# A change to a kernel

A Trainium2 kernel in raw Bass. Each change is traced through the code before it is run; then its result is given, and at the end why.

## The inputs

From the reference program:

~~~python
D_MODEL = 2048
BATCH = 1
SEQ = 512
DEPTH = 1
DEC_BATCH = 8
DEC_SEQ = 1
PAST_LEN = 2048
PAGE_SIZE = 128
N_HEADS = 16
N_KV_HEADS = 2
HEAD_DIM = 64
GROUP = N_HEADS // N_KV_HEADS
ATTN_WIDTH = N_HEADS * HEAD_DIM
KV_WIDTH = N_KV_HEADS * HEAD_DIM
WINDOW = 128
BLOCK = WINDOW
ROPE_THETA = 10000.0
CONV_WIDTH = D_MODEL // 2
CONV_K = 3
D_FF = 5632
PLE_DIM = 256
RMS_EPS = 1e-6
IN_COLS = ATTN_WIDTH + 2 * KV_WIDTH + 3 * CONV_WIDTH + 2 * D_MODEL
kernel_name = "hybrid_swa_sink_shortconv_convffn_step"
_drawn_inputs = setup_inputs
def setup_inputs(seed: int = 0) -> dict:
    key = jax.random.key(seed)
    ks = jax.random.split(key, 26)
    f32 = jnp.float32
    def nrm(k, shape, scale=1.0):
        return jax.random.normal(k, shape, f32) * scale
    def gain(k):
        return 1.0 + 0.05 * jax.random.normal(k, (DEPTH, D_MODEL), f32)
    return {
        "x_prompt": nrm(ks[0], (BATCH, SEQ, D_MODEL)),
        "x_sample": nrm(ks[1], (DEC_BATCH, DEC_SEQ, D_MODEL)),
        "state_attn_k": nrm(ks[2], (DEPTH, DEC_BATCH, WINDOW, N_KV_HEADS, HEAD_DIM)),
        "state_attn_v": nrm(ks[3], (DEPTH, DEC_BATCH, WINDOW, N_KV_HEADS, HEAD_DIM)),
        "state_conv": nrm(ks[4], (DEPTH, DEC_BATCH, CONV_K - 1, CONV_WIDTH)),
        "state_ffn_conv": nrm(ks[5], (DEPTH, DEC_BATCH, CONV_K - 1, D_FF)),
        "p_prompt": nrm(ks[6], (DEPTH, BATCH, SEQ, PLE_DIM)),
        "p_sample": nrm(ks[7], (DEPTH, DEC_BATCH, DEC_SEQ, PLE_DIM)),
        "norm_mix_pre": gain(ks[8]),
        "norm_mix_post": gain(ks[9]),
        "norm_ffn_pre": gain(ks[10]),
        "norm_ffn_post": gain(ks[11]),
        "w_in": nrm(ks[12], (DEPTH, D_MODEL, IN_COLS), D_MODEL ** -0.5),
        "attn_sinks": nrm(ks[13], (DEPTH, N_HEADS), 0.5),
        "conv_w": nrm(ks[14], (DEPTH, CONV_K, CONV_WIDTH), CONV_K ** -0.5),
        "w_attn_branch": nrm(ks[15], (DEPTH, ATTN_WIDTH, D_MODEL), ATTN_WIDTH ** -0.5),
        "w_conv_branch": nrm(ks[16], (DEPTH, CONV_WIDTH, D_MODEL), CONV_WIDTH ** -0.5),
        "b_gate": nrm(ks[17], (DEPTH, 2, D_MODEL), 0.02),
        "w_o": nrm(ks[18], (DEPTH, D_MODEL, D_MODEL), D_MODEL ** -0.5),
        "w_ffn_up": nrm(ks[19], (DEPTH, D_MODEL, 2 * D_FF), D_MODEL ** -0.5),
        "ffn_conv_w": nrm(ks[20], (DEPTH, CONV_K, D_FF), CONV_K ** -0.5),
        "ffn_conv_b": nrm(ks[21], (DEPTH, D_FF), 0.02),
        "w_ffn_down": nrm(ks[22], (DEPTH, D_FF, D_MODEL), D_FF ** -0.5),
        "w_ple": nrm(ks[23], (DEPTH, PLE_DIM, D_MODEL), PLE_DIM ** -0.5),
        "w_ple_gate": nrm(ks[24], (DEPTH, D_MODEL, D_MODEL), D_MODEL ** -0.5),
    }
def setup_inputs(seed=0):
    import zlib
    import numpy as np
    out = dict(_drawn_inputs(seed))
    spreads = {}
    factors = {'attn_sinks': 8.0, 'b_gate': 8.0, 'ffn_conv_b': 5.062}
    for name, (base, spread) in spreads.items():
        noise = np.random.default_rng([zlib.crc32(name.encode()), seed]).standard_normal(out[name].shape)
        drawn = base * np.exp(spread * noise) if base else spread * noise
        out[name] = __import__('jax').numpy.asarray(drawn.astype(out[name].dtype))
    for name, factor in factors.items():
        out[name] = (out[name] * factor).astype(out[name].dtype)
    return out
~~~

## The kernel

This version passes the check below. Parts that the changes do not touch are left out, as marked.

~~~python
from contextlib import ExitStack
import concourse.bass as bass
from concourse import mybir
import numpy as np
P = 128
D = 2048
KD = D // P
TP, TS = 512, 8
T = TP + TS
HALF = T // 2
HD, NH, NKV, GRP = 64, 16, 2, 8
KA = NH * HD // P
FF = 5632
KF = FF // P
# ... lines 15 to 20 left out
KH = 8
U_Q, U_CONV, U_SIG = 2, 6, 18
U_O, N_O = 32, KD // 2
U_UP = U_O + KD // 2
U_DOWN = U_UP + KF
DOWN_NK = (8, 8, 6)
U_GATE = U_DOWN + 8 * 3
U_END = U_GATE + KD // 2
SETS = ((0, U_O, 8), (U_O, 8, 8), (U_UP, KF, 8),
        (U_DOWN, 8, 8), (U_DOWN + 8, 8, 8), (U_DOWN + 16, 8, 6), (U_GATE, 8, 8))
NBR = 2 * KD
PLAIN = (0, U_UP, U_GATE)
# ... lines 33 to 60 left out
def build(nc, sstream, x_in, p_in, chan_in, sinkp_in, sinks_in, cstate_in, fstate_in,
# ... lines 62 to 65 left out
    with ExitStack() as ctx:
# ... lines 67 to 75 left out
        HB = KH * HALF * 4
        r_raw4 = region(4 * HB)
        r_op = region(10 * HB)
        r_w = region((8 + 1) * KH * P * 4 + 2 * 4 * 4 * P * 4)
# ... lines 80 to 86 left out
        s_raw = [[sub(f"s_raw{i}{q}", [P, KH * P]) for q in range(4)] for i in range(2)]
        s_one = sub("s_one", [P, KH * P])
# ... lines 89 to 91 left out
        raw4 = at("raw4", [P, 4, KH, HALF], r_raw4)
# ... lines 93 to 98 left out
        o_hi = [at(f"o_hi{j}", [P, KH, HALF], hi_at(j), f32r) for j in range(7)]
        slot_lo = {n: at(f"lo_{n}", [P, KH, HALF], slot_at[n], f32r) for n in SLOTS}
        slot_raw = {n: raw4[:, i, :, :] if i < 4 else at(f"raw_{n}", [P, KH, HALF], slot_at[n])
# ... lines 102 to 148 left out
        assert o[0] <= r_g + KD * XB
        o[0] = o_w
        g_in = [sub(f"g_in{i}", [P, T]) for i in range(2)]
        ma_sb = sub("ma_sb", [P, T])
        assert o[0] <= r_g + KD * XB
        y_sb = at("y_sb", [P, KD, T], r_g)
        o[0] = r_g + 8 * XB
        fzb = [sub(f"fzb{i}", [P, T + 2]) for i in range(2)]
        fcv = sub("fcv", [P, T])
        ge = sub("ge", [P, T])
        g_half = [sub(f"g_half{i}", [P, HALF]) for i in range(2)]
        fo = [sub(f"fo{i}", [P, T]) for i in range(2)]
        assert o[0] <= r_g + KD * XB, (o[0] - r_g, KD * XB)
        o[0] = r_g
        d_sb = [sub(f"d_sb{i}", [P, 2, T]) for i in range(2)]
        pl_sb = [sub(f"pl_sb{i}", [P, 2, T]) for i in range(2)]
        xx_sb = [sub(f"xx_sb{i}", [P, 2, T]) for i in range(2)]
        assert o[0] <= r_g + KD * XB
        d_first = at("d_first", [P, 2, T], hi_at(6))
        pl_first = at("pl_first", [P, 2, T], hi_at(6) + 2 * XB)
        assert 4 * XB <= HB
        sq_h = at("sq_h", [P, 2, HALF], r_c)
        nv_s = at("nv_s", [P, T], r_c)
        o[0] = r_c
        ident = sub("ident", [P, P])
        rotm = sub("rotm", [P, P])
        sinkp = sub("sinkp", [P, NH])
        sinks = sub("sinks", [P, 1])
        cs_s = sub("cs_s", [P, KA, TS])
        o[0] = max(o[0], r_c + XB)
        chan = sub("chan", [P, NCHAN])
        ones = sub("ones", [P, P])
        rstd = sub("rstd", [P, T])
        sq_acc = at("sq_acc", [P, 2, HALF], o[0] - XB)
        fs_s = sub("fs_s", [P, KF, TS])
        ctail = sub("ctail", [P, KA, TS + 2])
        ftail = sub("ftail", [P, KF, TS + 2])
        small = sub("small", [P, 6, 8])
        table_out = sub("table_out", [P, 8])
        assert o[0] <= nc.sbuf_usable_end, (o[0], nc.sbuf_usable_end)
        def scratch(name, shape):
            return nc.dram_tensor(name, shape, f32, kind="Internal").ap()
        q_scr = scratch("q_scr", [P, KA, T])
        a_scr = scratch("a_scr", [P, KA, T])
        b_scr = scratch("b_scr", [P, KA, T])
        g_scr = scratch("g_scr", [KD, P, 2, T])
        x_scr = scratch("x_scr", [P, KD, T])
        x2_scr = scratch("x2_scr", [P, KD, T])
        ple_scr = scratch("ple_scr", [P, KD, T])
        f_scr = scratch("f_scr", [2, P, KF, HALF])
        pair = [ctx.enter_context(nc.psum_tensor(f"pair{i}", [P, 2, 512], f32)) for i in range(4)]
        bank = [pair[2][:, 0, :], pair[2][:, 1, :], pair[3][:, 0, :], pair[3][:, 1, :]]
        def both(i):
            return pair[i][:, :, 0:HALF]
        def two(ap):
            return ap.rearrange("p (h t) -> p h t", h=2)
        def set_of(u):
            return max(s for s, (u0, _, _) in enumerate(SETS) if u >= u0)
        def is_first(u):
            return u == SETS[set_of(u)][0]
        def is_last(u):
            return u == U_END - 1 or is_first(u + 1)
        def nk_of(u):
            return SETS[set_of(u)][2]
        def is_second(u):
# ... lines 214 to 231 stand in the diff
        BR_S = len(SPLIT)
        SPLIT += [("br", m, h) for m in range(NBR) for h in range(2)]
        SPLIT += split_of(range(U_O, U_UP))
        PLE_S = len(SPLIT)
        SPLIT += [("ple", i, 0) for i in range(NPH)]
        SPLIT += split_of(range(U_UP, U_END))
        place = {x: n for n, x in enumerate(SPLIT)}
        def s_of(u, j, h=0):
            return place[u, j, h]
        def used_by(n):
            u, j, h = SPLIT[n]
            if u == "br":
                return BR_H + 2 * j + h
            return PLE_H + j if u == "ple" else h_of(u, j, h)
        def split_src(n):
            u, j, h = SPLIT[n]
            if u == "br":
                r, q = R_BR + j // 4, j % 4
                return r, q, s_raw[r % 2][q][:, h * 4 * P:(h + 1) * 4 * P]
            if u == "ple":
                r, q = R_PLE, j // 2
                return r, q, s_raw[r % 2][q][:, (j % 2) * 4 * P:(j % 2 + 1) * 4 * P]
            return r_of(u), {0: 0, 3: 1, 6: 3}.get(j), w_src(u, j, h)
        def w_src(u, j, h):
            raw = s_raw[r_of(u) % 2]
            src = (raw[0], s_one, raw[0], raw[1], raw[2], raw[1], raw[3])[j]
            n = nk_of(u) // 2 * P
            return src[:, h * n:(h + 1) * n]
        def x_tile(k):
            return raw4[:, 0:2, k, :] if k < KH else raw4[:, 2:4, k - KH, :]
        HOLDS = [("11", "12", t2, "21", "4", b22, "6")
                 for t2, b22 in (("E", "A"), ("E", "A"), ("E", "A"), ("A", "E"), ("E", "A"),
                                 ("A", "E"), ("A", "E"))]
        def halves(s, h):
            kh = SETS[s][2] // 2
            return slice(h * kh, (h + 1) * kh)
        def raw_of(s, j):
            if s == S_GATE and j in (0, 3, 5):
                k0, half = {0: (0, 0), 3: (KH, 0), 5: (KH, 1)}[j]
                return y_sb[:, k0:k0 + KH, half * HALF:(half + 1) * HALF]
            return slot_raw[HOLDS[s][j]]
        def b12_of(s):
            return y_sb[:, 0:KH, HALF:T] if s == S_GATE else slot_raw["12"]
        def lo_of(s, j):
            return slot_lo[HOLDS[s][j]]
        def slot_free(eng, s, j):
            if s == 1:
                eng.wait_ge(v_used, BR_H + 2 * NBR)
            elif s:
                before = HOLDS[s - 1].index(HOLDS[s][j])
                eng.wait_ge(v_used, h_of(SETS[s][0] - 1, before, 1) + 1)
        def sem(name):
            return ctx.enter_context(nc.semaphore(name))
        chan_ready = sem("chan_ready")
        tab_ready = sem("tab_ready")
        p_ready = sem("p_ready")
        X_PARTS = ((0, 1), (1, 2), (2, 4), (4, 6), (6, 8), (8, 10), (10, 12), (12, 14), (14, 16))
        x_part = [sem(f"x_part{i}") for i in range(len(X_PARTS))]
        kv_first = sem("kv_first")
        bias_half = sem("bias_half")
        sq_ready = sem("sq_ready")
        sq_added = sem("sq_added")
        x_rdy = sem("x_rdy")
        kv_used = sem("kv_used")
        kv_out = sem("kv_out")
# ... lines 297 to 399 left out
        def _(sp):
            def load(r, parts=(2, 0, 1, 3)):
                nk = DOWN_NK[2] if r_of(U_DOWN + 16) <= r < r_of(U_GATE) else KH
                for q in parts:
                    if r - 2 == 0:
                        sp.wait_ge(kv_used, (8, 16, 8, 16)[q])
                    elif R_BR <= r - 2 < R_BR + NBR // 4:
                        sp.wait_ge(v_lo_rdy, s_of("br", 4 * (r - 2 - R_BR) + q, 1) + 1)
                    elif r - 2 == R_PLE:
                        sp.wait_ge(v_lo_rdy, PLE_S + 2 * q + 2)
                    elif r >= 2:
                        w, j = unit_of(r - 2), (5, 5, 4, 6)[q]
                        if w in PLAIN:
                            sp.wait_ge(v_used, h_of(w, 0) + (6, 14, 6, 14)[q])
                        elif in_fp32(w, j):
                            sp.wait_ge(v_used, h_of(w, j, 1) + 1)
                        else:
                            sp.wait_ge(v_lo_rdy, s_of(w, j, 1) + 1)
                    sp.dma_start(s_raw[r % 2][q][:, 0:nk * P], sstream[r, q, :, 0:nk * P])\
                      .then_inc(s_rdy[r % 2][q], 16)
            def kv_piece(q, a, b, done):
                c = slice(a % KH * P, (a % KH + b - a) * P)
                sp.dma_start(s_raw[0][q][:, c], sstream[0, q, :, c]).then_inc(done, 16)
            for i, (a, b) in enumerate(X_PARTS):
                sp.dma_start(x_raw[:, a:b, :], x_in[:, a:b, :]).then_inc(x_part[i], 16)
                for q in (a // KH, 2 + a // KH):
                    if i == 0:
                        kv_piece(q, 0, 2, kv_first)
                    elif i > 1:
                        kv_piece(q, a, b, s_rdy[0][q] if b % KH == 0 else x_part[i])
# ... lines 430 to 439 left out
            def h_store(u):
# ... lines 441 to 445 left out
                elif kind(u) == "B":
# ... lines 447 to 490 left out
            def x_piece(u, dram, n, slot):
                name, upper, half = PIECES[n]
                product_done(u, HOLDS[set_of(u)].index(slot))
                sp.dma_start(slot_raw[slot], dram[:, upper * KH:(upper + 1) * KH,
# ... lines 495 to 569 left out
            def gate_in(i):
                if i == 0:
                    sp.wait_ge(v_used, h_of(U_GATE - 1, 6, 1) + 1)
                if i == 1:
                    sp.wait_ge(v_used, h_of(U_GATE + 1, 5, 1) + 1)
                    sp.wait_ge(o_rdy, 14 * S_GATE + 2 * low_order(S_GATE).index(5) + 2)
                    sp.wait_ge(t4_done, 2 * S_GATE + 2)
# ... lines 577 to 599 left out
            load(r_of(U_GATE) + 2)
# ... lines 601 to 603 left out
            for i in range(1, 8):
                u = U_GATE + i
# ... lines 606 to 616 left out
        def _(pe):
            def quarter_of(k):
                return s_raw[0][k // KH], s_raw[0][2 + k // KH], slice(k % KH * P, (k % KH + 1) * P)
            def x_half(k, h):
                return raw4[:, 2 * (k // KH) + h, k % KH, :]
# ... lines 622 to 630 left out
            for k in range(KD):
# ... lines 632 to 634 left out
                for n, w in enumerate(quarter_of(k)[:2]):
                    if k == 0:
                        pe.wait_ge(kv_first, 32)
                    if k % KH == KH - 2:
                        pe.wait_ge(s_rdy[0][2 * n + k // KH], 16)
# ... lines 640 to 747 left out
            def banks_free(s, u, j, parity):
# ... lines 749 to 763 left out
                if isinstance(u, int) and u - 1 in PLAIN and j in (0, 3):
                    pe.wait_ge(c11_out if j == 0 else c22_out, u)
            def plain_unit(s):
                u, _, nk = SETS[s]
# ... lines 768 to 771 left out
                for k in range(nk * 2):
                    pe.wait_ge((h_rdy, None, h2_rdy, None, None, None, xn_rdy)[s],
                               (KD if s == S_GATE else 0) + k + 1)
                    for n, outs in enumerate((((0, 1), (1, 1)), ((0, 0), (1, 0)))):
                        q = 2 * n + k // KH
                        if k % KH == 0:
                            pe.wait_ge(s_rdy[r % 2][q], 16 * (r // 2 + 1))
                        for h in range(2):
                            src = (y_sb[:, k, h * HALF:(h + 1) * HALF] if s == S_GATE
                                   else x_half(k, h))
                            a, b = outs[h]
                            mm = pe.matmul(pair[a][:, b, 0:HALF],
                                           s_raw[r % 2][q][:, k % KH * P:(k % KH + 1) * P], src,
# ... lines 785 to 787 left out
            def raw_product(s, u, j, parity):
                nk = SETS[s][2]
# ... lines 790 to 794 left out
                for h in range(2):
# ... lines 796 to 803 left out
                    elif 3 <= s <= 5:
                        pe.wait_ge(f_in[{0: 0, 3: 2, 5: 3}[j]], 16 * (s - 2))
                    w = w_src(u, j, h)
                    for kk in range(kh):
                        k = h * kh + kk
                        if s == 1 and is_first(u) and j in (0, 3, 5):
                            pe.wait_ge(merged_ready, (k if j == 0 else KH + k) + 1)
# ... lines 811 to 814 left out
            def first_unit(s):
                if SETS[s][0] in PLAIN:
                    plain_unit(s)
                    return
                mixed_unit(s, SETS[s][0], 0)
            def mixed_unit(s, u, parity):
                for j in range(7):
                    if in_fp32(u, j):
                        raw_product(s, u, j, parity)
                    else:
                        split_product(s, u, j, parity, lambda h: (s_of(u, j, h) + 1, s_of(u, j, h) % 4))
            def second_unit(s):
                mixed_unit(s, SETS[s][0] + 1, 1)
            def split_product(s, u, j, parity, weights):
                nk = SETS[s][2]
# ... lines 830 to 833 left out
                for h in range(2):
                    pe.wait_ge(o_rdy, 14 * s + 2 * low_order(s).index(j) + h + 1)
# ... lines 836 to 845 left out
            def unit(s, u, parity, also={}):
                u0 = SETS[s][0]
                late = s_of(u0 + 2, 0) - 14 * (u0 + 2)
# ... lines 849 to 856 left out
            def units(s):
                u0, n, _ = SETS[s]
# ... lines 859 to 895 left out
            def branch_step(m, p, n):
                if isinstance(m, int) and m == 0:
                    pe.wait_ge(m_ready, 16)
                elif isinstance(m, int) and m == 1:
# ... lines 900 to 946 left out
            for s in range(2, S_GATE + 1):
                if s == S_GATE:
# ... lines 949 to 954 left out
        def _(act):
# ... lines 956 to 965 left out
            for i, (a, b) in enumerate(X_PARTS):
                act.wait_ge(x_part[i], 16 if i < 2 or b % KH == 0 else 48)
# ... lines 968 to 970 left out
                    if k >= 2:
                        act.wait_ge(sq_added, max(k - 2, 1))
                    nc.scalar.activation(sq_a[k % 2][:, :], x_raw[:, k, :], ACT.Square)\
                      .then_inc(sq_ready, 1)
            warm(ACT.Sqrt, 0)
            root(0)
            bias = chan[:, C_BGATE:C_BGATE + 2 * KD]
            nc.scalar.activation(bias, bias, ACT.Copy, scale=0.5).then_inc(bias_half, 1)
            warm(ACT.Exp, 1)
            def v_high(n):
                if n >= len(SPLIT):
                    return
                if n >= 4:
                    act.wait_ge(v_used, used_by(n - 4) + 1)
                u, j, h = SPLIT[n]
                r, q, src = split_src(n)
                if q is None:
                    act.wait_ge({1: s1_done, 2: s2_done, 4: s3_done, 5: s4_done}[j], 2 * (u - earlier(u)) + h + 1)
                else:
                    act.wait_ge(s_rdy[r % 2][q], 16 * (r // 2 + 1))
                width = src.shape[1]
                nc.scalar.activation(v_hi[:, n % 4, 0:width], src, ACT.Copy,
                                     scale=0.5 if u == "br" else 1.0).then_inc(v_hi_rdy, 1)
            def o_high(s, j):
                u0 = SETS[s][0]
                if s == 1 and j <= 4:
                    act.wait_ge(v_used, BR_H + (NBR if j < 4 else 2 * NBR))
                elif s == 2 and j == 0:
                    act.wait_ge(v_used, PLE_H + NPH)
                elif s:
                    act.wait_ge(v_used, h_of(u0 - 1, j, 1) + 1)
                if s == 2 and 1 <= j <= 4:
                    act.wait_ge(ple_stored[j - 1], 16)
                if s == 2 and j == 5:
                    act.wait_ge(sum_ready, 3)
                if s == S_GATE and j == 6:
                    act.wait_ge(y_stored[0], 32)
                for h in range(2):
                    if j in (1, 2, 4, 6):
                        act.wait_ge({1: t1_done, 2: t2_done, 4: t3_done, 6: t4_done}[j], 2 * s + h + 1)
                    elif 3 <= s <= 5:
                        act.wait_ge(f_in[{0: 0, 3: 2, 5: 3}[j]], 16 * (s - 2))
                    else:
                        act.wait_ge((h_rdy, merged_ready, h2_rdy, None, None, None, xn_rdy)[s],
                                    (KD if s == S_GATE else 0) + (4 * h + 4 if j == 0 else KH + 4 * h + 4))
                    nc.scalar.activation(o_hi[j][:, halves(s, h), :], raw_of(s, j)[:, halves(s, h), :],
                                         ACT.Copy).then_inc(o_hi_rdy, 1)
            def copied(u, j, dst, done):
                act.wait_ge(v_used, h_of(u, j, 1) + 1)
                a, b = ((0, u % 2), (1, 1), (0, u % 2))[j]
                nc.scalar.activation(dst, pair[a][:, b, 0:HALF], ACT.Copy).then_inc(done, 1)
            def first_unit(s, evac):
                u = SETS[s][0]
                nxt = s_of(u, 5)
                o_high(s, 5)
                evac(u, 0)
                evac(u, 3)
                o_high(s, 6)
                evac(u, 5)
                v_high(nxt)
                v_high(nxt + 1)
                v_high(nxt + 2)
                v_high(nxt + 3)
                evac(u, 9)
                o_high(s, 3)
                evac(u, 11)
# ... lines 1037 to 1043 stand in the diff
                                          (d22, (1, 0), c22_out), (d21, (0, 0), c21_out)):
                    if dst is not None:
                        nc.scalar.activation(dst, pair[a][:, b, 0:HALF], ACT.Copy).then_inc(done, 1)
            def second_unit(s, evac):
                u = SETS[s][0] + 1
                nxt = s_of(u + 1, 0)
# ... lines 1050 to 1061 stand in the diff
                v_high(now + 1)
                for i in range(14):
                    evac(u, i)
                    if i in (0, 1, 2):
                        o_high(s, (1, 2, 4)[i])
                    if i == 4:
                        v_high(now + 2)
                        v_high(now + 3)
                    if i in (6, 7):
                        v_high(now + i - 2)
                    if i >= 10:
                        v_high(nxt + i - 10)
            def unit(u, evac, ahead=14):
                n = s_of(u, 0)
                for i in range(14):
                    if (u, i // 2, i % 2) in place and s_of(u, i // 2, i % 2) + 4 < n + ahead:
                        v_high(s_of(u, i // 2, i % 2) + 4)
                    evac(u, i)
                    if u == U_GATE + 2 and i == 2:
                        o_high(S_GATE, 6)
            def by(s, evac, first=None, last=14):
                u0, n, _ = SETS[s]
                if u0 not in PLAIN:
                    first_unit(s, first or evac)
                second_unit(s, evac)
                for u in range(u0 + 2, u0 + n):
                    unit(u, evac, 16 if u == U_O - 1 else 18 if u == U_UP - 1 else 14 if u == u0 + n - 1 else 18)
            def sq_count(u, m):
                return 4 * (u - U_O) + m if u < U_UP else 1 + 4 * N_O + 4 * (u - U_DOWN - 16) + m
            def y_square(u, m):
                n = sq_count(u, m)
                if n >= 2:
                    act.wait_ge(sq_h_added, n)
                i = (u - U_O) if u < U_UP else (u - U_DOWN - 16)
                act.wait_ge((c11_out, c22_out, c12_out, c21_out)[m], u + 1)
                t, half = ((0, 0), (1, 1), (0, 1), (1, 0))[m]
                nc.scalar.activation(sq_h[:, (n if u < U_UP else n + 1) % 2, :],
                                     y_sb[:, 2 * i + t, half * HALF:(half + 1) * HALF],
                                     ACT.Square).then_inc(sq_h_rdy, 1)
            def y_evac(squares, copies):
                def evac(u, i):
                    n = (u - U_O) if u < U_UP else (u - U_DOWN) % 8
                    if u == U_DOWN + KH // 2 and i == 0:
                        act.wait_ge(f_stored[0], 32 * (KF // 2))
                        act.wait_ge(f_stored[1], 32 * (KF // 2))
                    if copies and i == (0 if is_first(u) else 1):
                        copied(u, 0, y_sb[:, 2 * n, 0:HALF], r1_out)
                    if copies and i == 3:
                        copied(u, 1, y_sb[:, 2 * n + 1, HALF:T], r5_out)
                    if copies and i == 5:
                        copied(u, 2, y_sb[:, 2 * n, HALF:T], r2_out)
                    if squares:
                        if i == 9:
                            y_square(u, 0)
                        if i == 11:
                            y_square(u, 1)
                        if i == 0 and not is_first(u):
                            y_square(u - 1, 2)
                        if i == 2 and not is_first(u):
                            y_square(u - 1, 3)
                return evac
            def p_high():
                act.wait_ge(p_ready, 16)
                for k in range(KP):
                    nc.scalar.activation(p_hi[:, k, :], p_raw[:, k, :], ACT.Copy).then_inc(p_split_hi, 1)
# ... lines 1127 to 1181 left out
            def h_evac(u, i):
# ... lines 1183 to 1186 left out
                if i == (0 if is_first(u) else 1):
# ... lines 1188 to 1229 left out
            v_high(BR_S + 2)
            v_high(BR_S + 3)
# ... lines 1232 to 1234 left out
            for m in range(NBR):
                if m + 2 < NBR:
                    v_high(BR_S + 2 * m + 4)
                    v_high(BR_S + 2 * m + 5)
# ... lines 1239 to 1260 left out
            for t in range(6):
                ple_evac(t)
                if t % 2 and t < 4:
                    v_high(PLE_S + 4 + t // 2)
            v_high(PLE_S + 6)
# ... lines 1266 to 1268 left out
            v_high(PLE_S + 7)
# ... lines 1270 to 1292 left out
            def up_evac(u, i):
# ... lines 1294 to 1298 left out
                if i == (0 if is_first(u) else 1):
# ... lines 1300 to 1325 left out
            y_square(U_GATE - 1, 2)
            y_square(U_GATE - 1, 3)
            root(3)
            warm(ACT.Sigmoid, 5)
            def d_of(u):
                return d_first if u == U_GATE else d_sb[u % 2]
# ... lines 1332 to 1336 left out
            def gate_evac(u, i):
                g = u - U_GATE
# ... lines 1339 to 1344 left out
                if i == (0 if is_first(u) else 1):
                    if g == 1:
                        act.wait_ge(x2_stored[0], 16)
                        act.wait_ge(o_rdy, 14 * S_GATE + 2)
                        act.wait_ge(t3_done, 2 * S_GATE + 2)
# ... lines 1350 to 1358 left out
            act.wait_ge(v_used, h_of(U_GATE - 1, 6, 1) + 1)
            d = d_first
            plain_unit(S_GATE, d[:, 0, 0:HALF], d[:, 0, HALF:T], d[:, 1, HALF:T], d[:, 1, 0:HALF])
            by(S_GATE, gate_evac)
# ... lines 1363 to 1365 left out
        def _(dve):
# ... lines 1367 to 1550 left out
            def v_low(n):
                if n >= len(SPLIT):
                    return
                dve.wait_ge(v_hi_rdy, n + 1)
                src = split_src(n)[2]
                width = src.shape[1]
                high = v_hi[:, n % 4, 0:width].bitcast(f32)
                if SPLIT[n][0] == "br":
                    ins = dve.scalar_tensor_tensor(out=v_lo[:, n % 4, 0:width], in0=src, scalar=0.5,
                                                   in1=high, op0=ALU.mult, op1=ALU.subtract)
                else:
                    ins = dve.tensor_tensor(v_lo[:, n % 4, 0:width], src, high, ALU.subtract)
                ins.then_inc(v_lo_rdy, 1)
# ... lines 1564 to 1569 left out
            def s1(u, h):
# ... lines 1571 to 1573 left out
                if u:
                    last = h if nk_of(u) == nk_of(u - 1) else 1
                    if is_second(u - 1) or is_first(u - 1) and u - 1 not in PLAIN:
                        dve.wait_ge(v_used, h_of(u - 1, 1, last) + 1)
                    if u - 1 not in PLAIN:
                        dve.wait_ge(s2_done, 2 * (u - 1 - earlier(u - 1)) + last + 1)
                dve.tensor_tensor(w_src(u, 1, h), quarter(u, 2, h), quarter(u, 3, h), ALU.add)\
                   .then_inc(s1_done, 1)
            def s3(u, h):
                if u >= U_END:
                    return
                loaded(u, 0)
                dve.tensor_tensor(quarter(u, 2, h), quarter(u, 0, h), quarter(u, 2, h), ALU.subtract)\
                   .then_inc(s3_done, 1)
            def s2(u, h):
                if u >= U_END:
                    return
                if in_fp32(u, 0):
                    dve.wait_ge(v_used, h_of(u, 0, h) + 1)
                dve.wait_ge(s1_done, 2 * (u - earlier(u)) + h + 1)
                dve.tensor_tensor(quarter(u, 0, h), w_src(u, 1, h), quarter(u, 0, h), ALU.subtract)\
                   .then_inc(s2_done, 1)
            def s4(u, h):
                loaded(u, 1)
                if in_fp32(u, 3):
                    dve.wait_ge(v_used, h_of(u, 3, h) + 1)
                dve.wait_ge(s2_done, 2 * (u - earlier(u)) + h + 1)
                dve.tensor_tensor(quarter(u, 1, h), quarter(u, 1, h), quarter(u, 0, h), ALU.subtract)\
                   .then_inc(s4_done, 1)
            def pieces(s, *ns):
                if 3 <= s <= 5:
                    for n in ns:
                        dve.wait_ge(f_in[n], 16 * (s - 2))
            def rows_done(u, k):
                dve.wait_ge(v_used, h_of(u, 0) + max(k - 1, 1))
            def t1(s, h):
                pieces(s, 0, 1)
                if s in (0, 2):
                    rows_done(SETS[s][0], 4 * h + 3)
                k = halves(s, h)
                dve.tensor_tensor(slot_raw["12"][:, k, :], b12_of(s)[:, k, :], raw_of(s, 0)[:, k, :],
                                  ALU.subtract).then_inc(t1_done, 1)
            def t2(s, h):
                pieces(s, 3)
                if h == 0:
                    slot_free(dve, s, 2)
                dve.wait_ge(t1_done, 2 * s + h + 1)
                k = halves(s, h)
                dve.tensor_tensor(raw_of(s, 2)[:, k, :], raw_of(s, 5)[:, k, :], raw_of(s, 1)[:, k, :],
                                  ALU.subtract).then_inc(t2_done, 1)
            def t3(s, h):
                if h == 0:
                    slot_free(dve, s, 4)
                dve.wait_ge(t2_done, 2 * s + h + 1)
                k = halves(s, h)
                dve.tensor_tensor(raw_of(s, 4)[:, k, :], raw_of(s, 2)[:, k, :], raw_of(s, 0)[:, k, :],
                                  ALU.subtract).then_inc(t3_done, 1)
            def t4(s, h):
                pieces(s, 2)
                if h == 0:
                    slot_free(dve, s, 6)
                k = halves(s, h)
                dve.tensor_tensor(raw_of(s, 6)[:, k, :], raw_of(s, 3)[:, k, :], raw_of(s, 2)[:, k, :],
                                  ALU.subtract).then_inc(t4_done, 1)
            def o_low(s, j):
                if s == S_GATE and j == 5:
                    slot_free(dve, s, 5)
                for h in range(2):
                    u = SETS[s][0]
                    if in_fp32(u + 1, j) and (s < S_GATE or j not in (0, 3, 5)):
# ... lines 1644 to 1649 stand in the diff
                                      o_hi[j][:, k, :].bitcast(f32), ALU.subtract).then_inc(o_rdy, 1)
            def both_halves(f, *a):
                f(*a, 0)
                f(*a, 1)
            def produced(u, j):
                dve.wait_ge(v_used, h_of(u, j, 1) + 1)
            def x_bank(u):
                return pair[0][:, u % 2, 0:HALF]
            y_bank, z_bank = pair[1][:, 0, 0:HALF], pair[1][:, 1, 0:HALF]
            def first_unit(s, evac):
                u = SETS[s][0]
                if s > 2:
                    both_halves(t1, s)
                both_halves(t2, s)
                evac(u, 0)
                both_halves(s2, u)
                evac(u, 1)
                now = s_of(u, 5)
                both_halves(t3, s)
                evac(u, 2)
                both_halves(t4, s)
                o_low(s, 5)
                evac(u, 5)
                s4(u, 0)
                v_low(now)
                s4(u, 1)
                v_low(now + 1)
                evac(u, 7)
                o_low(s, 6)
                v_low(now + 2)
                v_low(now + 3)
                evac(u, 9)
                both_halves(s1, u + 1)
                both_halves(s3, u + 1)
                evac(u, 11)
                o_low(s, 3)
                evac(u, 13)
            def plain_unit(s):
                u = SETS[s][0]
                both_halves(s1, u + 1)
                both_halves(s3, u + 1)
                both_halves(t1, s)
# ... lines 1692 to 1699 stand in the diff
                if u - 1 not in PLAIN:
                    now = s_of(u, 3)
                    v_low(now)
                    v_low(now + 1)
                    evac(u, 0)
                    both_halves(s2, u)
                    evac(u, 1)
                    o_low(s, 0)
                    both_halves(s4, u)
                    evac(u, 2)
                    v_low(now + 2)
                    v_low(now + 3)
                    evac(u, 3)
                    both_halves(s1, u + 1)
                    evac(u, 4)
                    o_low(s, 1)
                    evac(u, 5)
                    v_low(now + 4)
                    v_low(now + 5)
                    evac(u, 7)
                    o_low(s, 2)
                    both_halves(s3, u + 1)
                    evac(u, 9)
                    o_low(s, 4)
                    v_low(nxt)
                    v_low(nxt + 1)
                    evac(u, 11)
                    both_halves(s2, u + 1)
                    v_low(nxt + 2)
# ... lines 1729 to 1735 stand in the diff
                    if i in (0, 1):
                        s2(u, i)
                    if i in (2, 3):
                        s1(u + 1, i - 2)
                    if i in (6, 7):
# ... lines 1741 to 1748 stand in the diff
                        s2(u + 1, i - 11)
                evac(u, 13)
            def unit(u, evac, last):
                n = s_of(u, 0)
                ahead = 16 if u == U_O - 1 else 14 if last and u != U_UP - 1 else 18
                adds = set_of(u) in (4, 5)
                first = (1, 3, 5, 9) if adds else (9,)
                for i in range(14):
                    if i in first:
# ... lines 1758 to 1764 stand in the diff
                    if i in (8, 9) and u != U_O - 1 and u + 1 not in PLAIN:
                        s1(u + 1, i - 8)
                    if i in (10, 11) and u != U_O - 1 and u + 1 not in PLAIN:
                        s3(u + 1, i - 10)
                    if i in (12, 13) and not last:
                        s2(u + 1, i - 12)
                    if i not in first:
                        evac(u, i)
            def by(s, evac, first=None):
                u0, n, _ = SETS[s]
                if u0 in PLAIN:
                    plain_unit(s)
                else:
                    first_unit(s, first or evac)
                second_unit(s, evac)
                for u in range(u0 + 2, u0 + n):
                    unit(u, evac, u == u0 + n - 1)
            def sums(u, i, d11, d12, d22):
                if i == 7:
                    produced(u, 3)
                    dve.wait_ge(r1_out, u + 1 - earlier(u))
                    dve.tensor_tensor(d11, y_bank, d11, ALU.add).then_inc(c11_out, 1)
                if i == 9:
                    produced(u, 4)
                    dve.wait_ge(r5_out, u + 1 - earlier(u))
                    dve.tensor_tensor(d22, x_bank(u), d22, ALU.add).then_inc(c22_out, 1)
                if i == 11:
                    produced(u, 5)
                    dve.wait_ge(r2_out, u + 1 - earlier(u))
                    dve.tensor_tensor(d12, z_bank, d12, ALU.add).then_inc(c12_out, 1)
            def sq_count(u, m):
                return 4 * (u - U_O) + m if u < U_UP else 4 * N_O + 4 * (u - U_DOWN - 16) + m
            def add_square(u, m):
                n = sq_count(u, m)
                half = (0, 1, 1, 0)[m]
                dve.wait_ge(sq_h_rdy, n + 1)
                dve.wait_ge(sq_h_added, n + 1 if n < 4 * N_O else n + 2)
                dve.tensor_tensor(sq_acc[:, half, :], sq_acc[:, half, :], sq_h[:, n % 2, :], ALU.add)\
                   .then_inc(sq_h_added, 1)
            def y_evac(adds, squares=False):
                def evac(u, i):
                    n = (u - U_O) if u < U_UP else (u - U_DOWN) % 8
                    ta, tb = y_sb[:, 2 * n, :], y_sb[:, 2 * n + 1, :]
                    d11, d12, d21, d22 = ta[:, 0:HALF], ta[:, HALF:T], tb[:, 0:HALF], tb[:, HALF:T]
                    if adds and i == 1:
                        produced(u, 0)
                        dve.tensor_tensor(d11, x_bank(u), d11, ALU.add).then_inc(r1_out, 1)
                    if adds and i == (2 if is_first(u) else 3):
                        produced(u, 1)
                        dve.tensor_tensor(d22, z_bank, d22, ALU.add).then_inc(r5_out, 1)
                    if adds and i == 5:
                        produced(u, 2)
                        dve.tensor_tensor(d12, x_bank(u), d12, ALU.add).then_inc(r2_out, 1)
                    sums(u, i, d11, d12, d22)
                    if squares:
                        if i == 2 and not is_first(u):
                            add_square(u - 1, 2)
                        if i == 4 and not is_first(u):
                            add_square(u - 1, 3)
                        if i == 11:
                            add_square(u, 0)
                        if i == 13:
                            add_square(u, 1)
                    if i == 13:
                        produced(u, 6)
# ... lines 1830 to 1932 left out
            v_low(BR_S + 2)
            v_low(BR_S + 3)
            for m in range(NBR):
                branch(m)
                if m + 2 < NBR:
                    v_low(BR_S + 2 * m + 4)
                    v_low(BR_S + 2 * m + 5)
                if 4 <= m < 4 + KA:
                    br_low(1, m - 4)
                if m == KD + KH + 1:
                    dve.wait_ge(merged_ready, KH)
# ... lines 1944 to 1973 left out
            v_low(PLE_S + 4)
            invert(1)
            v_low(PLE_S + 5)
            dve.wait_ge(rstd_ready, 2)
            new_x(C_MIXPOST, 0, {3: lambda: v_low(PLE_S + 6), 10: lambda: v_low(PLE_S + 7)})
# ... lines 1979 to 2044 left out
            add_square(U_GATE - 1, 2)
            add_square(U_GATE - 1, 3)
# ... lines 2047 to 2050 left out
            def d_of(u):
                return d_first if u == U_GATE else d_sb[u % 2]
            def gate_mul(u, n):
                i = u - U_GATE
# ... lines 2055 to 2058 left out
            def gate_add(u, n):
                i = u - U_GATE
# ... lines 2061 to 2066 left out
            def gate_evac(u, i):
                d = d_of(u)
                if u > U_GATE:
                    muls, adds = ((6, 7), (10, 11)) if u == U_GATE + 1 else ((1, 2), (3, 6))
# ... lines 2071 to 2078 left out
            by(S_GATE, gate_evac)
# ... lines 2080 to 2131 left out
def kernel(**inputs):
# ... lines 2133 to 2142 left out
    def quads(w1, w2, k1, k2):
        nk, nt = len(k1), w1.shape[1] // P
        out = np.zeros((nt, 4, P, KH * P), f)
# ... lines 2146 to 2152 left out
    def branch(w):
        return w.reshape(KA, P, KD, P).transpose(2, 1, 0, 3).reshape(KD // 4, 4, P, KH * P)
    lower, upper = range(KH), range(KH, 2 * KH)
# ... lines 2156 to 2158 left out
    ple = wp.reshape(KP, P, 4, 4, P).transpose(2, 1, 3, 0, 4).reshape(1, 4, P, KH * P)
# ... lines 2160 to 2162 left out
    sparts = [quads(kvw[:, 0:P], kvw[:, P:2 * P], lower, upper), gates[0:U_Q], pairs_of(qw[:, pairs]),
              conv.reshape(-1, 4, P, KH * P), gates[U_Q:],
# ... lines 2165 to 2241 left out
~~~

## The check

Each version is built for the chip and then run in the instruction-level simulator with its race detector on. The run must end, and the outputs must be finite and agree with the reference within bounds. A version can fail by a data race, a semaphore race, a deadlock, NaN or inf, wrong values, a read of memory that it has not written, or a refusal by the build. The simulator fills memory that was never written with NaN and refuses most reads of bytes that still belong to an earlier tile. The race detector takes semaphore waits and drains, with what follows from them, as order. Queue order serves between TensorE's matmuls and transposes, except in the row-tile case below; on another engine it does not order a compute instruction's write after an earlier compute instruction's read, whatever the distance. It also counts as data races, when nothing orders them, two engines on one PSUM bank and 32-partition quadrant, reads included; two matmuls from different row tiles of one tiling mode into one bank and quadrant; and two Pool instructions in which different Q7 cores both read or both write the same 16 partitions, the cores being counted from each operand's start partition. A wait on an engine's compute instruction covers its earlier compute instructions. Most reads of SBUF or PSUM bytes last written under another tensor's name are refused, padding included.

## Change 1, to the kernel above

~~~diff
--- before.py
+++ after.py
@@ -214,18 +214,20 @@
             return u > 0 and is_first(u - 1)
         def earlier(u, s=None):
             return sum(p <= (u if s is None else SETS[s][0]) for p in PLAIN)
+        S_GATE = len(SETS) - 1
         def in_fp32(u, j):
             s = set_of(u)
             if SETS[s][0] in PLAIN:
-                return is_first(u) or is_second(u)
+                return is_first(u) or is_second(u) and j not in ((5,) if s == S_GATE else (5, 6))
             return is_first(u) and j < 5 or is_second(u) and j in (0, 1, 2, 4)
-        S_GATE = len(SETS) - 1
         def low_order(s):
             if SETS[s][0] not in PLAIN:
                 return 5, 6, 3, 0, 1, 2, 4
-            return (0, 3, 1, 5, 2, 4, 6) if s == S_GATE else (0, 1, 2, 3, 4, 5, 6)
+            return (0, 3, 1, 5, 2, 4, 6) if s == S_GATE else (6, 5, 0, 1, 2, 3, 4)
         def high_order(s):
-            return (0, 1, 2, 3, 4, 5, 6) if SETS[s][0] in PLAIN else low_order(s)
+            if SETS[s][0] not in PLAIN:
+                return low_order(s)
+            return (0, 3, 5, 1, 2, 4, 6) if s == S_GATE else (0, 1, 2, 6, 5, 3, 4)
         def split_of(units):
             return [(u, j, h) for u in units for j in range(7) if not in_fp32(u, j) for h in range(2)]
         SPLIT = split_of(range(U_O))
@@ -1037,7 +1039,7 @@
                 o_high(s, 0)
             def plain_unit(s, d11, d12, d22, d21):
                 u = SETS[s][0]
-                for j in range(5):
+                for j in high_order(s)[0:6 if s == S_GATE else 5]:
                     o_high(s, j)
                 act.wait_ge(v_used, h_of(u, 6, 1) + 1)
                 for dst, (a, b), done in ((d11, (0, 1), c11_out), (d12, (1, 1), c12_out),
@@ -1050,12 +1052,14 @@
                 if u - 1 in PLAIN:
                     for i in range(14):
                         evac(u, i)
-                        if i == 1:
-                            o_high(s, 5)
-                        if u < U_GATE and i == 3:
-                            o_high(s, 6)
-                        if 8 <= i < 12:
-                            v_high(nxt + i - 8)
+                        if u < U_GATE and i in (1, 3):
+                            o_high(s, 3 + i // 2)
+                        if i in (7, 8):
+                            v_high(s_of(u, 5, i - 7))
+                        if u < U_GATE and i in (8, 9):
+                            v_high(s_of(u, 6, i - 8))
+                        if i >= 10:
+                            v_high(nxt + i - 10)
                     return
                 now = s_of(u, 3)
                 v_high(now)
@@ -1644,6 +1648,8 @@
                         dve.wait_ge(v_used, h_of(u + 1, j, h) + 1)
                     elif in_fp32(u, j) and u not in PLAIN:
                         dve.wait_ge(v_used, h_of(u, j, h) + 1)
+                    elif s < S_GATE and j == 5:
+                        rows_done(u, KH + 4 * h + 3)
                     dve.wait_ge(o_hi_rdy, 14 * s + 2 * high_order(s).index(j) + h + 1)
                     k = halves(s, h)
                     dve.tensor_tensor(lo_of(s, j)[:, k, :], raw_of(s, j)[:, k, :],
@@ -1692,8 +1698,8 @@
                 both_halves(t2, s)
                 both_halves(t3, s)
                 both_halves(t4, s)
-                if s == S_GATE:
-                    o_low(s, 0)
+                for j in (0,) if s == S_GATE else (6, 5):
+                    o_low(s, j)
             def second_unit(s, evac):
                 u = SETS[s][0] + 1
                 nxt = s_of(u + 1, 0)
@@ -1729,7 +1735,7 @@
                     v_low(nxt + 3)
                     evac(u, 13)
                     return
-                lows = {1: 3, 3: 1, 4: 5, 5: 2, 9: 4} if s == S_GATE else {2 * j + 1: j for j in range(6)}
+                lows = {1: 3, 3: 1, 4: 5, 5: 2, 9: 4} if s == S_GATE else {1: 0, 3: 1, 5: 2, 8: 3, 9: 4}
                 for i in range(14):
                     if i < 13:
                         evac(u, i)
@@ -1741,8 +1747,13 @@
                         s4(u, i - 6)
                     if i in (8, 9):
                         s3(u + 1, i - 8)
+                    if i == 7:
+                        v_low(s_of(u, 5))
+                        v_low(s_of(u, 5) + 1)
                     if i in lows:
                         o_low(s, lows[i])
+                    if u < U_GATE and i in (8, 9):
+                        v_low(s_of(u, 6, i - 8))
                     if i >= 10:
                         v_low(nxt + i - 10)
                     if i in (11, 12):
@@ -1758,7 +1769,7 @@
                         evac(u, i)
                     if (u, i // 2, i % 2) in place and s_of(u, i // 2, i % 2) + 4 < n + ahead:
                         v_low(s_of(u, i // 2, i % 2) + 4)
-                    if is_second(u - 1) and u - 2 in PLAIN and i == (5 if u > U_GATE else 1):
+                    if u == U_GATE + 2 and i == 5:
                         o_low(set_of(u), 6)
                     if i in (4, 5):
                         s4(u, i - 4)
~~~

### Trace

1. The hunks in order.
 - `in_fp32`: in a plain set's second unit, products 5 and 6 (sets 0 and 2) or 5 only (gate) become split. `SPLIT`, `place`, `s_of` and `used_by` move with it. `S_GATE` is defined earlier.
 - `low_order` and `high_order`: index tables for `o_rdy` and `o_hi_rdy`.
 - ACT `plain_unit`: issues `o_high` in the new order, five products or six.
 - ACT `second_unit`: `o_high` 3 and 4, the new `v_high` calls, and the `nxt` pieces two trips later.
 - `o_low`: a `rows_done` wait for product 5.
 - DVE `plain_unit`: `o_low` 6 and 5.
 - DVE `second_unit`: new `lows` and `v_low` calls.
 - DVE `unit`: `o_low(…, 6)` is kept for the gate only.

2. Do the ACT order and `high_order` agree? For sets 0 and 2, `high_order(s)[0:5]` issues 0,1,2,6,5. Then `if u < U_GATE and i in (1, 3): o_high(s, 3 + i // 2)` issues 3 at i=1 and 4 at i=3. The sequence is 0,1,2,6,5,3,4, as listed. For the gate, `[0:6]` issues 0,3,5,1,2,4, and `o_high(S_GATE, 6)` follows in unit U_GATE+2. Every set still gives 14 increments. The counts agree.

3. Do the DVE order and `low_order` agree? For sets 0 and 2, `plain_unit` issues 6,5, then `{1: 0, 3: 1, 5: 2, 8: 3, 9: 4}` issues 0,1,2,3,4. That equals (6,5,0,1,2,3,4). Gate: 0, then 3,1,5,2,4, then 6 in U_GATE+2 at i=5. That equals its tuple. No product is issued twice, because the old call at i=1 of the third unit is gone.

4. Set 0, new split numbers: (1,5,0)=0, (1,5,1)=1, (1,6,0)=2, (1,6,1)=3, and `nxt`=4. ACT issues 0 at i=7, 1 and 2 at i=8, 3 at i=9, and 4..7 at i=10..13. `v_high(4)` waits for the use of piece 0, which is product 5 half 0, and `v_high(7)` for product 6 half 1. DVE issues 0 and 1 at i=7, 2 at i=8, 3 at i=9, then 4..7. Both queues take the pieces in numerical order, so `v_hi_rdy >= n+1` names the right piece. The third unit continues with `s_of(...) + 4` from 8.

5. The gate adds only two numbers, n and n+1, with `nxt`=n+2. The (u,6) lookups are guarded by `u < U_GATE`, so `place` has no missing key. `v_high(nxt+2)` at i=12 waits for product 5 half 0, and nxt+3 at i=13 for half 1. PE needs neither of those before product 5. No cycle there.

6. Are the weights of product 5 ready? `split_src` gives q=None and waits `s4_done` at `2 * (u - earlier(u)) + h + 1`. For u=1, `earlier`=1, so the counts are 1 and 2. DVE runs s4(u,0) at i=6 and s4(u,1) at i=7, before the `v_low` block in the same trip. Each s4 waits for fp32 product 3 of its half, and PE reaches that without split weights. DVE then waits for ACT's piece 1, behind ACT's `evac(u, 8)`. That callback is partly left out for sets 0 and 2; product 4 itself needs none of the pieces still to come. Nothing printed closes a cycle. Product 6 uses untouched quarter 3, loaded with q=3.

7. Is `s_raw` refilled too early? `load` uses (5,5,4,6)[q], and for q=0 the wait moves from `v_used` of product 5 to `v_lo_rdy` of (w,5,1). Quarter 0 is still read directly by PE in fp32 product 2. Does the new wait cover that read? On DVE, s4(u,1) precedes `v_low` and waits `h_of(u, 3, h) + 1`, and PE issues product 2 before product 3. The Trainium skill's TensorE page states that matmuls complete in program order, so that wait covers product 2. Quarter 1 (product 3, s4, both split reads) is covered likewise. Quarter 3 is covered by `v_lo_rdy` of (w,6,1), whose `v_low` waited for ACT's read. For the gate, product 6 stays fp32 and keeps `v_used`.

8. Product 5's operand for sets 0 and 2 sits in slot "A", and `o_low(5)` overwrites it from raw to low in place. The plain unit reads that slot as `x_half(k, 1)` for k≥8. The new wait is `rows_done(u, KH + 4 * h + 3)`: h=0 gives k=11, count 10; h=1 gives k=15, count 14. `load` treats 6 and 14 as the ends of rows 7 and 15, so the convention matches. h=0 writes local rows 0..3, which are k=8..11. The second unit no longer reads raw A, since product 5 is split.

9. DVE's `t2` also reads raw A, and DVE queue order does not order the later write after that read. `o_low(5)` waits `o_hi_rdy` at index 4; ACT's earlier `o_high(2)` had waited `t2_done`. The order therefore runs t2, ACT, `o_low`. ACT's own read of A is covered by the same count. Slot "6": `o_high(6)` waits `t4_done`, and `o_low(6)` waits index 3. PE has no raw read of it left.

10. Are `o_hi[5]` and `o_hi[6]` written too early? In set 2, `o_high(6)` waits `h_of(u0 - 1, 6, 1) + 1`, and 5 waits the previous product 5 and `sum_ready` 3. Both guards travel with the call. In set 0, ACT has already waited t4, so DVE's earlier reads of any alias are finished. The placement of `hi_at` and the producer of `sum_ready` are left out. Nothing printed puts that producer behind DVE's `plain_unit`.

11. Can the plain unit stall? DVE now waits there for 14 plain increments and for `o_high(5)`. PE's plain unit needs `h_rdy`, `h2_rdy` and loaded weights, not `o_rdy`. ACT's `o_high(6)` needs t4, which precedes `o_low` on DVE and needs rows up to 7, freed slots and, through `s1` and `s3` ahead of it, the next unit's loaded weights. No cycle is visible.

12. Gate operand 5 is in `y_sb`, whose bytes `gate_in(1)` reuses through the overlay. Its waits include product 5 of U_GATE+1 and `o_rdy` at `low_order(S_GATE).index(5)`, index 3 as before; this covers the ACT and DVE reads. `o_high(5)` now runs earlier, after `xn_rdy` KD+12 and KD+16. `d_first` is at `hi_at(6)`, apart from `o_hi[5]`. The low part goes to slot "E" under `slot_free(dve, s, 5)`.

13. PE's split products wait `o_rdy` by `low_order` and weights by `s_of + 1`. Low 5 and 6 are issued in `plain_unit`, their weights at i=7..9, before PE needs them at positions 10..13. No new operand kind, tensor or PSUM bank appears: these are the existing ACT copies and DVE subtracts on SBUF.

14. The riskiest access is the in-place write of slot "A" while the plain unit may still stream it; `rows_done(u, KH + 4 * h + 3)` closes it. The quarter 0 refill closes through the product 3 wait in s4. What remains is risk in left-out callbacks and aliases. The forecast is a pass.

Verdict before the run: it passes the check (chance of passing: 73 in 100).

### Result

The version deadlocked.

~~~text
DeadlockException: Deadlock detected!
simulate(): machine quiescent with 30 timeline(s) still parked — deadlock:
  core 0 I-15594: parked on SemWait { wait: SyncWait { sync_type: semaphore, id: 191, ant_name: Some("s4_done"), wait_mode: sem_ge_imm, wait_value: Some(63), wait_reg: None }, receive_overhead_ns: 8 }
  core 0 I-22994: parked on SemWait { wait: SyncWait { sync_type: semaphore, id: 194, ant_name: Some("v_used"), wait_mode: sem_ge_imm, wait_value: Some(526), wait_reg: None }, receive_overhead_ns: 11 }
  core 0 I-29391: parked on SemWait { wait: SyncWait { sync_type: semaphore, id: 218, ant_name: Some("h2_rdy"), wait_mode: sem_ge_imm, wait_value: Some(16), wait_reg: None }, receive_overhead_ns: 8 }
  core 0 I-664: parked on SemWait { wait: SyncWait { sync_type: semaphore, id: 193, ant_name: Some("v_lo_rdy"), wait_mode: sem_ge_imm, wait_value: Some(490), wait_reg: None }, receive_overhead_ns: 0 }
  core 0 I-8923: parked on SemWait { wait: SyncWait { sync_type: semaphore, id: 193, ant_name: Some("v_lo_rdy"), wait_mode: sem_ge_imm, wait_value: Some(489), wait_reg: None }, receive_overhead_ns: 29 }
[cut]
~~~

## Trying a fix

The new branch `elif s < S_GATE and j == 5` in `o_low` omits a plain-set test, so set 1's mixed first unit, u=32, takes it. A plain unit's rows are not a mixed unit's: there `rows_done(u, 15)` asks for 14 increments, the whole unit. PE awaits `v_lo_rdy` 489, piece 488: 4 + 30·14 + 64 precede unit 32's product 5; SP's 490 is its other half. ACT's 63 = 2·31 + 1 is `s4(32, 0)`, which follows `o_low(s, 5)` on DVE. DVE's 526 is likely 512 + 14, with `h_of(32, 0)` left out, and needs products 5 and 6: a cycle. `h2_rdy` 16 is downstream; the message is cut. Sets 3 to 5 would repeat it. The wait is needed only where plain rows read slot "A", so the branch itself needs the test.

~~~diff
--- before.py
+++ after.py
@@ -1649,5 +1649,5 @@
                     elif in_fp32(u, j) and u not in PLAIN:
                         dve.wait_ge(v_used, h_of(u, j, h) + 1)
-                    elif s < S_GATE and j == 5:
+                    elif u in PLAIN and s < S_GATE and j == 5:
                         rows_done(u, KH + 4 * h + 3)
                     dve.wait_ge(o_hi_rdy, 14 * s + 2 * high_order(s).index(j) + h + 1)
~~~

Sets 1, 3, 4 and 5 return to the guards they had before the change, so DVE reaches `s4(32, 0)` and ACT and PE can go on. Sets 0 and 2 keep the row wait before slot "A" is overwritten; set 0 already ran through with it. No count or space changes. The remaining risk is that set 2 or the gate, which the deadlock kept from running, hides a second fault in left-out callbacks or aliases. Chance of passing: 80 in 100.

The patched version passed the check.

The run confirms the cause: with the plain-set test the deadlock is gone and the whole check passes (not run on a chip), so no second fault showed in sets 2 to 5 or the gate. The patch cures the fault. It gives up no part of the change: sets 0 and 2 keep the row wait before slot "A" is overwritten.

## Why change 1 failed

A wait must not count work that needs what the waiting engine has still to supply. Before the change, product 5 in a mixed set's `o_low` waited only for ACT's high part. That sufficed, since PE never reads operand 5 raw there and `t3`'s wait on `t2_done` covers DVE's own raw read in `t2`. A chip would hang too (not run): the Trainium skill's page on debugging hangs lists unsatisfiable semaphore waits as a cause.

The trace in hindsight. Step 8 went wrong. It took `rows_done(u, KH + 4 * h + 3)` as a wait of "sets 0 and 2", but the printed condition is `s < S_GATE and j == 5`. Step 1 had already dropped the condition, and step 11 asked only whether the plain unit can stall.

The mixed `first_unit` on DVE is printed: `o_low(s, 5)` stands before `s4(u, 0)` and `v_low(now)`. Evaluating the branches of `o_low` for U_O with `is_first(u) and j < 5` and `is_second(u) and j in (0, 1, 2, 4)` would have sent product 5 to the new one.

Step 14 ranked that same wait as the line that closes the riskiest access. That holds for the plain sets; the trace did not ask what the line does elsewhere. Its sentence that the remaining risk lies in left-out callbacks and aliases was false: the condition, `o_low` and the mixed `first_unit` are all printed.

To carry over. When a new wait is added to a helper shared by several kinds of set, evaluate its condition for every set that calls it, and check that the awaited count does not include work that needs, directly or through other engines, something the waiting engine issues only after the wait.
